# A change to a kernel

A Trainium2 kernel in raw Bass. Each change is traced through the code before it is run; then its result is given, and at the end why.

## The inputs

From the reference program:

~~~python
D_MODEL = 1024
BATCH = 1
SEQ = 256
DEPTH = 2
GRID_W = 64
CTX_LEN = 256
HEAD_DIM = 64
ROPE_PAIRS_PER_AXIS = HEAD_DIM // 4
ROPE_THETA = 10000.0
EPS = 1e-6
Q_BLOCK = 128
NA_HEADS = 8
WIN_ROWS = 8
WIN_COLS = 16
GQA_HEADS = 8
GQA_KV_HEADS = 2
NA_W = NA_HEADS * HEAD_DIM
GQA_Q_W = GQA_HEADS * HEAD_DIM
GQA_KV_W = GQA_KV_HEADS * HEAD_DIM
AB_SPLITS = [NA_W, 2 * NA_W, 3 * NA_W, 3 * NA_W + GQA_Q_W, 3 * NA_W + GQA_Q_W + GQA_KV_W]
AB_IN = 3 * NA_W + GQA_Q_W + 2 * GQA_KV_W
AB_OUT = NA_W + GQA_Q_W
DIFF_HEADS = D_MODEL // (2 * HEAD_DIM)
DIFF_W = DIFF_HEADS * 2 * HEAD_DIM
DIFF_IN = 3 * DIFF_W
N_EXPERTS = 64
TOP_K = 8
D_EXPERT = D_MODEL // 4
ROUTED_SCALE = 2.5
MOE_BLOCK = 128
N_EVEN = (DEPTH + 1) // 2
N_ODD = DEPTH // 2
kernel_name = 'hybrid_na_gqa_diffattn_moe_dit'
_drawn_inputs = setup_inputs
def setup_inputs(seed: int = 0) -> dict:
    key = jax.random.key(seed)
    keys = jax.random.split(key, 29)
    D, E, F = D_MODEL, N_EXPERTS, D_EXPERT
    def normal(i, shape, scale):
        return jax.random.normal(keys[i], shape, jnp.float32) * scale
    def gain(i, shape):
        return 1.0 + normal(i, shape, 0.05)
    return {
        'x': normal(0, (BATCH, SEQ, D), 1.0),
        'c': normal(1, (BATCH, D), 1.0),
        'ctx': normal(2, (BATCH, CTX_LEN, D), 1.0),
        'c_ctx': normal(3, (D,), 1.0),
        'ada_w': normal(4, (DEPTH, D, 6 * D), 0.5 * D ** -0.5),
        'ada_b': normal(5, (DEPTH, 6 * D), 0.02),
        'norm_mix': gain(6, (DEPTH, D)),
        'norm_ffn': gain(7, (DEPTH, D)),
        'ab_w_in': normal(8, (N_EVEN, D, AB_IN), D ** -0.5),
        'ab_w_out': normal(9, (N_EVEN, AB_OUT, D), AB_OUT ** -0.5),
        'na_rpb': normal(10, (N_EVEN, NA_HEADS, 2 * WIN_ROWS - 1, 2 * WIN_COLS - 1), 0.05),
        'gqa_q_gain': gain(11, (N_EVEN, HEAD_DIM)),
        'gqa_k_gain': gain(12, (N_EVEN, HEAD_DIM)),
        'diff_w_in': normal(13, (N_ODD, D, DIFF_IN), D ** -0.5),
        'diff_w_out': normal(14, (N_ODD, DIFF_W, D), DIFF_W ** -0.5),
        'diff_lq1': normal(15, (N_ODD, HEAD_DIM), 0.1),
        'diff_lk1': normal(16, (N_ODD, HEAD_DIM), 0.1),
        'diff_lq2': normal(17, (N_ODD, HEAD_DIM), 0.1),
        'diff_lk2': normal(18, (N_ODD, HEAD_DIM), 0.1),
        'diff_sub_gain': gain(19, (N_ODD, 2 * HEAD_DIM)),
        'router_w': normal(20, (DEPTH, D, E), D ** -0.5),
        'router_bias': normal(21, (DEPTH, E), 0.01),
        'expert_w_gate': normal(22, (DEPTH, E, D, F), D ** -0.5),
        'expert_w_up': normal(23, (DEPTH, E, D, F), D ** -0.5),
        'expert_w_down': normal(24, (DEPTH, E, F, D), F ** -0.5),
        'shared_w_gate': normal(25, (DEPTH, D, F), D ** -0.5),
        'shared_w_up': normal(26, (DEPTH, D, F), D ** -0.5),
        'shared_w_down': normal(27, (DEPTH, F, D), F ** -0.5),
        'final_norm': gain(28, (D,)),
    }
def setup_inputs(seed=0):
    import zlib
    import numpy as np
    out = dict(_drawn_inputs(seed))
    spreads = {}
    factors = {'na_rpb': 8.0,
     'gqa_q_gain': 5.254,
     'gqa_k_gain': 6.732,
     'diff_lk1': 2.781,
     'diff_lk2': 3.674,
     'diff_sub_gain': 3.006}
    for name, (base, spread) in spreads.items():
        noise = np.random.default_rng([zlib.crc32(name.encode()), seed]).standard_normal(out[name].shape)
        drawn = base * np.exp(spread * noise) if base else spread * noise
        out[name] = jnp.asarray(drawn.astype(out[name].dtype))
    for name, factor in factors.items():
        out[name] = (out[name] * factor).astype(out[name].dtype)
    return out
~~~

## The kernel

This version passes the check below. Parts that the changes do not touch are left out, as marked.

~~~python
from contextlib import ExitStack
import numpy as np
import concourse.bass as bass
from concourse import mybir
F32 = mybir.dt.float32
BF16 = mybir.dt.bfloat16
I32 = mybir.dt.int32
ALU = mybir.AluOpType
ACT = mybir.ActivationFunctionType
AX = mybir.AxisListType.X
P = 128
D = 1024
KD = D // P
# ... lines 14 to 34 left out
SLOTS = 128
BIG = 16384
# ... lines 37 to 53 left out
UNIT = 32
UNITS = SLOTS // UNIT
# ... lines 56 to 61 left out
        assert sorted(set(rank for rank, _ in units)) == list(range(E)) and len(units) == sum(caps)
        self.R = (len(units) + UNITS - 1) // UNITS
        self.U = self.R * UNITS
# ... lines 65 to 73 left out
        self.at = {rank: q for q, rank in enumerate(self.seq)}
# ... lines 75 to 100 left out
        places, at = {}, 0
# ... lines 102 to 108 left out
        places, width = self.places()
# ... lines 110 to 145 left out
    for half in range(2):
# ... lines 147 to 151 left out
    put("iota", np.tile(np.arange(512), (P, 1)))
# ... lines 153 to 173 left out
    put("tok_hi", np.tile(P * np.arange(TILES) - BIG, (P, 1)))
# ... lines 175 to 178 left out
class Stage:
    def __init__(self, core, name):
        self.core, self.nc, self.name, self.sems = core, core.nc, name, []
# ... lines 182 to 186 left out
    def sb(self, name, shape, dt=F32):
        return self.stack.enter_context(self.nc.sbuf_tensor(f"{self.name}_{name}", shape, dt))
    def sem(self, name):
        s = self.sem_stack.enter_context(self.nc.semaphore(f"{self.name}_{name}"))
        self.sems.append(s)
        return s
# ... lines 193 to 206 left out
        self.eng, self.sem, self.n = eng, sem, 0
# ... lines 208 to 211 left out
BLOCK = 512
STREAM = 4
AB_FIRST = 3
HEAD_LO, HEAD_HI = 7, 10
# ... lines 216 to 236 left out
    def feed(self, sp, upto, first, used=None):
# ... lines 238 to 250 left out
class Core:
    def __init__(self, nc, ctx, a):
        def sb(name, shape, dt=F32):
            return ctx.enter_context(nc.sbuf_tensor(name, shape, dt))
# ... lines 255 to 258 left out
        self.cols = sb("cols", [P, P])
# ... lines 260 to 266 left out
        self.ps = ctx.enter_context(nc.psum_tensor("ps", [P, 8, 512], F32))
# ... lines 268 to 270 left out
    def c(self, name):
        return self.const[:, CONST[name][0]:CONST[name][1]]
    def piece(self, i, n=1):
# ... lines 274 to 283 left out
        self.core, self.jobs, self.first = core, jobs, first
        self.sum_banks, self.col_banks = sum_banks, col_banks
        self.part = st.sb("part", [P, 2, BLOCK])
# ... lines 287 to 291 left out
        core, nc = self.core, self.core.nc
# ... lines 293 to 302 left out
        core, nc = self.core, self.core.nc
# ... lines 304 to 315 left out
    def dve_finish_layer(self, link, layer, mine=None):
        core, nc = self.core, self.core.nc
        per = BLOCK // P
        mine = mine or [b for l, b in self.jobs if l == layer]
        lo, hi = per * min(mine), per * (max(mine) + 1)
# ... lines 321 to 323 left out
        for which in range(2):
# ... lines 325 to 348 left out
        self.core, self.jobs, self.first, self.bank = core, jobs, first, bank
        part = st.sb("part", [P, 2, BLOCK])
        self.part = [part[:, 0, :], part[:, 1, :]] + [rows[:, i * BLOCK:(i + 1) * BLOCK] for i in range(2, PARTS)]
# ... lines 352 to 358 left out
        self.sums, self.turns = 0, 0
        self.rows = {l: rows[:, i * BLOCK:(i + 1) * BLOCK] for i, l in enumerate(self.layers)}
    def pe_sums(self, pe, n):
        core, nc = self.core, self.core.nc
# ... lines 363 to 367 left out
        self.sums = n + 1
# ... lines 369 to 380 left out
        at = 8 * self.of[layer].index(n)
# ... lines 382 to 386 left out
        core, nc = self.core, self.core.nc
        last, blocks = self.of[layer][-1], len(self.of[layer])
# ... lines 389 to 398 left out
        at, blocks = self.layers.index(layer), len(self.of[layer])
        dve.wait_ge(self.layer_turned, at + 1)
        mine = [self.jobs[n][1] for n in self.of[layer]]
        turned = self.core.ps[:, self.bank, 0:8 * blocks].rearrange("p (j n s) -> p j n s", j=4, s=STREAMS)
        runs = [(i, next((m for m in range(i, blocks) if m + 1 == blocks or mine[m + 1] != mine[m] + 1)) + 1)
                for i in range(blocks) if i == 0 or mine[i] != mine[i - 1] + 1]
        for lo, hi in runs:
# ... lines 406 to 410 left out
        for lo, hi in runs:
# ... lines 412 to 414 left out
        core, nc = self.core, self.core.nc
# ... lines 416 to 437 left out
        self.core, self.tiles = core, tiles
# ... lines 439 to 458 left out
MOD_BLOCKS = 6 * D // BLOCK
MOD_FIRST = 2 * D // BLOCK
# ... lines 461 to 468 left out
        turned, taken = st.sem("turned"), [st.sem("taken_dve"), st.sem("taken_act")]
        mod_ready = st.sem("mod_ready")
        part = st.sb("part", [P, BLOCK])
# ... lines 472 to 638 left out
        self.core, self.a, self.w = core, a, w
# ... lines 640 to 647 left out
        self.qk_ready, self.turned = st.sem("qk_ready"), st.sem("turned")
        self.taken = [st.sem("taken_dve"), st.sem("taken_act")]
# ... lines 650 to 669 left out
        core, nc = self.core, self.core.nc
        gain, sq, ss, sk, tmp, kdup = self.gain, self.sq, self.ss, self.sk, self.tmp, self.kdup
        q, k = self.w.qb, self.w.kvb[:, :, 0:GQA_KV * HEAD]
        link = Chain(dve, self.own)
# ... lines 674 to 721 left out
        summed, taken = st.sem("summed"), st.sem("taken")
# ... lines 723 to 798 left out
        turned, pT_ready, summed, out_done = st.sem("turned"), st.sem("pT_ready"), st.sem("summed"), st.sem("out_done")
# ... lines 800 to 802 left out
        rest = LateModulation(core, st, [(0, b) for b in range(MOD_FIRST, MOD_BLOCKS)] + [(1, b) for b in range(MOD_BLOCKS) if not HEAD_LO <= b < HEAD_HI],
                              core.stream.start["ada_rest"], 7, core.pool[:, 3, :])
# ... lines 805 to 970 left out
def project_out(core, layer, which_w, tiles, oT_at, r, sw, heads=None):
    nc = core.nc
    streams = sorted({t // 2 for t in tiles})
    NT, NS = len(tiles), len(streams)
    LAST = NT - 1
    ffn_gate = r.ffn_gate
# ... lines 977 to 983 left out
        summed, added, own = st.sem("summed"), st.sem("added"), st.sem("own")
        gates_in, ffn_gates_in = st.sem("gates_in"), st.sem("ffn_gates_in")
        turned, h_dve, h_act = st.sem("turned"), st.sem("h_dve"), st.sem("h_act")
# ... lines 987 to 1183 left out
class EvenBuffers:
    def __init__(self, core, stack):
        nc = core.nc
        def sb(name, shape):
            return stack.enter_context(nc.sbuf_tensor(name, shape, F32))
# ... lines 1189 to 1198 left out
class SharedWeights:
    def __init__(self, core, stack, a, layer):
        nc = core.nc
        def sb(name, shape):
            return stack.enter_context(nc.sbuf_tensor(f"{name}{layer}", shape, F32))
        self.a, self.layer = a, layer
        self.places, width = PLANS[layer].places()
        self.rw, self.bias, self.table = sb("rw", [P, KD, E]), sb("rbias", [P, E]), sb("table", [P, width])
# ... lines 1207 to 1219 left out
class Routing:
    def __init__(self, core, stack, a, layer, tiles, out):
        nc = core.nc
        NT = len(tiles)
        self.out = out
        self.layer, self.plan, self.tiles = layer, PLANS[layer], tiles
        self.streams = sorted({t // 2 for t in tiles})
        self.ffn_gate = stack.enter_context(nc.sbuf_tensor(f"ffn_gate{layer}", [P, len(self.streams), D], F32))
# ... lines 1228 to 1248 left out
def feed_forward(core, r, sw, final_norm):
    nc = core.nc
    plan, layer, tiles = r.plan, r.layer, r.tiles
    U, R, W = plan.U, plan.R, plan.W
    GU, DR = plan.gu_ring, plan.d_ring
    NT, t0 = len(tiles), tiles[0]
    T = NT * P
    EARLY = GU - 1 if GU > STREAM else GU
    LAG = EARLY - STREAM
    last = r.out is not None
    XS = RING - 1 if last else RING
    with Stage(core, f"ffn{layer}") as st:
# ... lines 1261 to 1270 left out
        hrow = core.piece(2, 2)
# ... lines 1272 to 1276 left out
        key, hits, caps = st.sb("key", [P, E]), st.sb("hits", [P, E]), st.sb("caps", [P, E])
# ... lines 1278 to 1291 stand in the diff
        part = st.sb("part", [P, 3, BATCH])
        gate = st.sb("gate", [P, plan.batches * BATCH])
        index = st.sb("index", [P, plan.batches * BATCH, 2], I32)
# ... lines 1295 to 1302 stand in the diff
        sg, hid = st.sb("sg", [P, 2, F]), st.sb("hid", [P, 2, F])
        hidT = st.sb("hidT", [P, 2, KF, SLOTS])
        shared_wgu = sw.wgu[:].rearrange("p k g f -> p (k g f)")
        if GU == STREAM:
            y = shared_wgu[:, 0:2 * D].rearrange("p (i d) -> p i d", i=2)
# ... lines 1308 to 1317 stand in the diff
            table_of = st.sb("table_of", [P, 1])
            back_ready, summed, gain_in, gained, stored = (
                st.sem(n) for n in ("back_ready", "summed", "gain_in", "gained", "stored"))
# ... lines 1321 to 1328 left out
        r.slots = wgu
# ... lines 1330 to 1334 left out
        pm_ready, v_ready, g_ready, g_taken = (st.sem(n) for n in ("pm_ready", "v_ready", "g_ready", "g_taken"))
        eid_sum, eid_ready, capd_ready, cap_sum = (st.sem(n) for n in ("eid_sum", "eid_ready", "capd_ready", "cap_sum"))
# ... lines 1337 to 1343 stand in the diff
# ... lines 1344 to 1353 left out
        hot_ready, info_sum, index_ready, own = (st.sem(n) for n in ("hot_ready", "info_sum", "index_ready", "own"))
        xa_turned, xb_turned, xa_ready, xb_ready = (st.sem(n) for n in ("xa_turned", "xb_turned", "xa_ready", "xb_ready"))
        gu_ready, silu_ready, hid_ready = st.sem("gu_ready"), st.sem("silu_ready"), st.sem("hid_ready")
        hid_turned, hidT_ready = st.sem("hid_turned"), st.sem("hidT_ready")
        down0_ready, down1_ready = st.sem("down0_ready"), st.sem("down1_ready")
        y0_ready, y1_ready = st.sem("y0_ready"), st.sem("y1_ready")
# ... lines 1360 to 1368 left out
        v_bank, g_bank = (lambda i: 2 + i // 2), (lambda i: 4 + i // 2)
        back = [(i, half) for i in range(NT) for half in range(2)]
        back_bank = lambda n: (1, 6, 3, 5)[n] if last else (1, 6)[n % 2]
        sh_bank = lambda i: 4 if i % 2 == 0 else 6 if last else 2
        gu_bank = lambda n: 0 if last else n % 2
        down_bank = lambda half: 1 if last else 2 + half
        x_bank = lambda half: 2 if last else 4 + half
        hid_bank, (info_bank, info_at) = (3, (3, F)) if last else (6, (7, 0))
        fb_x_bank, fb_place_bank, fb_hid_bank, (fb_info_bank, fb_info_at) = (2, 1, 1, (1, F)) if last else (4, 4, 6, (7, 0))
        sum_bank = lambda i, half: 4 + 2 * i + half
# ... lines 1379 to 1398 left out
        def pe_shared_gate_up(pe, i, lo=0, hi=KD):
            if i >= 2:
                pe.wait_ge(sh_hid, i - 1)
            for k in range(lo, hi):
                mm = nc.tensor.matmul(core.ps[:, i % 2, :], h(k, i), sw.wgu[:, k].rearrange("p g f -> p (g f)"),
                                      start=k == 0, stop=k == KD - 1)
            if hi == KD:
                mm.then_inc(sh_gu, 1)
# ... lines 1407 to 1529 left out
        def dve_info(dve, b, link):
            m = len(plan.batch_rounds(b))
            lo, hi = b * BATCH, b * BATCH + m
            dve.wait_ge(info_sum, b + 1)
            sums = core.ps[:, info_bank, info_at:info_at + 18 * m].rearrange("p (m c) -> p m c", c=18)
            mine = own_slots[:].rearrange("p (o c) -> p o c", o=1).to_broadcast([P, m, 16])
# ... lines 1536 to 1543 left out
            nc.vector.tensor_scalar(index[:, lo:hi, 1], part[:, 2, 0:m], float(TOP_K * BIG), None,
                                    ALU.add).then_inc(index_ready, 1)
        def pe_turn(pe, n, half):
# ... lines 1547 to 1551 left out
            elif n >= 1:
                pe.wait_ge(xb_ready if last else (xa_ready, xb_ready)[half], n)
            for k in range(4 * half, 4 * half + 4):
# ... lines 1555 to 1563 stand in the diff
                pe.wait_ge(xa_ready, c + 1)
            elif c >= 1:
                pe.wait_ge(xb_ready, c)
# ... lines 1567 to 1579 stand in the diff
                dve.wait_ge(gu_ready, 2 * (c // 2) - 2)
            nc.vector.tensor_copy(made_x(c, 0), core.ps[:, x_bank(0), :]).then_inc(xa_ready, 1)
        def act_take_made(act, c):
            act.wait_ge(xb_turned, c + 1)
            if c >= 4:
                act.wait_ge(gu_ready, 2 * (c // 2) - 2)
            nc.scalar.copy(made_x(c, 1), core.ps[:, x_bank(1), :]).then_inc(xb_ready, 1)
        def dve_pair_hot(dve, p):
# ... lines 1588 to 1590 left out
            where = place_u[:, :, p * 2 * UNITS:(p + 1) * 2 * UNITS]
# ... lines 1592 to 1618 stand in the diff
            if n >= 2:
                dve.wait_ge(gu_ready, n - 1)
            nc.vector.tensor_copy(xT[:, n % 2, 0:4, :].rearrange("p k c -> p (k c)"),
                                  core.ps[:, x_bank(0), :]).then_inc(xa_ready, 1)
        def act_take_x(act, n):
            act.wait_ge(xb_turned, n + 1)
            if n >= 2:
                act.wait_ge(gu_ready, n - 1)
            nc.scalar.copy(xT[:, n % 2, 4:8, :].rearrange("p k c -> p (k c)"),
                           core.ps[:, x_bank(1), :]).then_inc(xb_ready, 1)
# ... lines 1629 to 1635 stand in the diff
                if q in SPLIT:
# ... lines 1637 to 1679 left out
        def pe_down(pe, n, half):
            if half == 0:
# ... lines 1682 to 1691 stand in the diff
                                          wd_at(q % DR, half, k), start=k == 0, stop=k == KF - 1,
                                          skip_group_check=True, tile_position=(0, lo))
            mm.then_inc((down0_ready, down1_ready)[half], 1)
# ... lines 1695 to 1701 stand in the diff
            for i in range(NT):
                for half in range(2):
                    nc.tensor.matmul(core.ps[:, sum_bank(i, half), :], core.c("ident"),
                                     core.x[:, tiles[i], half * 512:(half + 1) * 512], start=True, stop=False,
                                     skip_group_check=True)
# ... lines 1707 to 1729 stand in the diff
                dve.wait_ge(scattered[n % 2], 16 * (n // 2))
            nc.vector.tensor_scalar(y[:, n % 2, 0:512], core.ps[:, down_bank(0), :], gate[:, n:n + 1], None,
                                    ALU.mult).then_inc(y0_ready, 1)
        def act_y(act, n):
# ... lines 1734 to 1736 left out
            nc.scalar.activation(y[:, n % 2, 512:D], core.ps[:, down_bank(1), :], ACT.Copy,
                                 scale=gate[:, n:n + 1]).then_inc(y1_ready, 1)
        def sums_of(i, half):
            return core.ps[:, sum_bank(i, half), :]
        def out_half(i, half):
            return core.xn[:, i, half * 512:(half + 1) * 512]
        def act_final_square(act, j):
            half, i = j // NT, j % NT
            act.wait_ge(summed, R + j)
            nc.scalar.activation(core.pool[:, 4, j * 512:(j + 1) * 512], sums_of(i, half), ACT.Square,
                                 accum_out=ss[:, half, i:i + 1]).then_inc(sq_ready, 1)
        def act_final_root(act, i):
            act.wait_ge(var_ready, i + 2)
            nc.scalar.activation(rs[:, 2, i:i + 1], rs[:, 1, i:i + 1], ACT.Sqrt).then_inc(root_ready, 1)
# ... lines 1751 to 1826 left out
        def fb_dve(dve, b, e, n, link):
            dve.wait_ge(fb_free, n + 1)
# ... lines 1829 to 1834 stand in the diff
# ... lines 1835 to 1837 left out
            nc.vector.tensor_copy(fb_sum[:, 0:3], core.ps[:, fb_info_bank, fb_info_at:fb_info_at + 3]).then_inc(own, 1)
            dve.wait_ge(own, link.n + 2 * n + 1)
            nc.vector.scalar_tensor_tensor(out=fb_sum[:, 3:4], in0=fb_sum[:, 2:3], scalar=float(TOP_K),
                                           in1=fb_sum[:, 0:1], op0=ALU.mult, op1=ALU.add).then_inc(own, 1)
# ... lines 1842 to 1847 left out
            nc.vector.tensor_copy(fb_xT.rearrange("p (h k) c -> p h (k c)", h=2),
                                  core.ps[:, fb_x_bank:fb_x_bank + 2, :]).then_inc(fb_xT_ready, 1)
# ... lines 1850 to 1855 left out
            if not last:
                nc.vector.tensor_scalar(rows, core.ps[:, 2:4, :], fb_sum[:, 1:2], None, ALU.mult).then_inc(fb_y_ready, 1)
                return
            nc.vector.scalar_tensor_tensor(out=rows, in0=core.ps[:, 2:4, :], scalar=fb_sum[:, 1:2],
# ... lines 1860 to 1866 stand in the diff
# ... lines 1867 to 1869 left out
        def fb_pe(pe, b, e, n):
            pe.wait_ge(fb_hot_ready, n + 1)
            for i in range(NT):
                mm = nc.tensor.matmul(core.ps[:, fb_info_bank, fb_info_at:fb_info_at + 3], fb_hot[:, i, :], fb_info[:, i, :], start=i == 0, stop=i == NT - 1)
            mm.then_inc(fb_summed, 1)
# ... lines 1875 to 1883 stand in the diff
                    mm = nc.tensor.transpose(core.ps[:, fb_x_bank + k // 4, (k % 4) * P:(k % 4 + 1) * P], xs[:, 0, k:D:KD],
# ... lines 1885 to 1902 left out
            if last:
                pe.wait_ge(fb_y_ready, n + 1)
# ... lines 1905 to 1911 stand in the diff
        bias_in, wgu_in, wd_in = sw.bias_in, sw.wgu_in, sw.wd_in
        with nc.Block(no_gpsimd_drain=True) as block:
            @block.sync
            def _(sp):
# ... lines 1916 to 1929 left out
                if not last:
                    for n in range(core.stream.start["ada1_head"], core.stream.end["ada1_head"]):
                        slot = n % STREAM
# ... lines 1933 to 1939 stand in the diff
# ... lines 1940 to 1964 left out
            def _(act):
                act_last_rows(act)
# ... lines 1967 to 1986 stand in the diff
                    act_take_made(act, 0)
                for i in range(1, NT):
                    act_shared_silu(act, i)
                if last:
                    act_take_made(act, 1)
# ... lines 1992 to 1994 left out
                for n in range(R):
# ... lines 1996 to 2003 stand in the diff
# ... lines 2004 to 2015 left out
            def _(dve):
                link = Chain(dve, own)
                info = slot_info
                pairs = NT // 2
                mine = own_slots[:].rearrange("p (s c) -> p s c", c=4)
# ... lines 2021 to 2053 left out
                nc.vector.tensor_scalar(pm[:], sw.t("unit"), one[:, 1:2], None, ALU.is_equal).then_inc(pm_ready, 1)
                dve.wait_ge(pm_ready, 1)
                link(nc.vector.tensor_tensor(caps[:], pm[:, U:W], sw.t("caps"), ALU.mult))
                link(nc.vector.tensor_reduce(one[:, 2:3], caps[:], AX, ALU.add))
                nc.vector.tensor_scalar(hits[0:E], core.c("ident")[0:E, 0:E], one[0:E, 2:3], None,
                                        ALU.mult).then_inc(capd_ready, 1)
                dve.wait_ge(eid_sum, 1)
# ... lines 2061 to 2076 stand in the diff
                                              ALU.is_gt)
                for i in range(0 if last else NT):
                    slot_j = info[:, i, :, 0:16].rearrange("p r (s c) -> p r s c", c=4)[:, :, :, 3]
# ... lines 2080 to 2090 stand in the diff
                    if c < 2:
                        for i in range(NT):
                            ins = nc.vector.tensor_tensor(g[i], g[i], cell[i][:, :, :, c], ALU.subtract)
# ... lines 2094 to 2104 left out
                base = sw.t("base").rearrange("p (o u) -> p o u", o=1).to_broadcast([P, NT, U])
                nc.vector.tensor_tensor(place_u[:], work_u[:], base, ALU.subtract).then_inc(scratch_free, 1)
                dve.wait_ge(scratch_free, 1)
# ... lines 2108 to 2113 stand in the diff
# ... lines 2114 to 2139 left out
                for n in range(R):
# ... lines 2141 to 2153 left out
                    elif not last and n + 1 < R:
                        dve_take_x(dve, n + 1)
                    if not last:
                        dve_take_hidden(dve, n)
# ... lines 2158 to 2164 stand in the diff
                        dve_info(dve, b, link)
# ... lines 2166 to 2181 left out
            def _(pe):
                pe.wait_ge(wgu_in, 32)
                part = 4 if NT > 2 else 1
# ... lines 2185 to 2204 left out
                nc.tensor.matmul(core.ps[0:1, 7, 384:384 + E], core.c("tok_lo")[0:E], pm[0:E, U:W], start=True,
                                 stop=True).then_inc(eid_sum, 1)
# ... lines 2207 to 2235 left out
                if last:
                    pe_shared_gate_up(pe, 0, part, KD // 2)
                    place_rows()
# ... lines 2239 to 2250 stand in the diff
                        turn_back(n)
                    pe.wait_ge(taken, 2 * NT - 1)
                    pe_shared_gate_up(pe, 1)
# ... lines 2254 to 2278 left out
                for n in range(R):
                    b = n // BATCH + 1
# ... lines 2281 to 2287 stand in the diff
                            pe_turn_hidden(pe, n)
# ... lines 2289 to 2322 left out
def combine_project(core, a, r, w):
    nc = core.nc
    COLS = BLOCK
# ... lines 2326 to 2329 left out
    with Stage(core, "mix1") as st:
# ... lines 2331 to 2339 left out
        turned, h_dve, h_act = st.sem("turned"), st.sem("h_dve"), st.sem("h_act")
        summed, kv_taken, q_taken = st.sem("summed"), st.sem("kv_taken"), st.sem("q_taken")
# ... lines 2342 to 2517 left out
        self.core, self.w, self.t, self.banks = core, w, t, banks
        self.rs = st.sb(f"head_rs{t}", [P, 3, DIFF_HEADS])
        self.rows = core.pool[:, 4, t * D:(t + 1) * D]
        self.var_ready, self.root_ready, self.inverse, self.rows_ready, self.turned = (
            st.sem(f"head_{n}{t}") for n in ("var", "root", "inverse", "rows", "turned"))
        self.taken = [st.sem(f"head_taken{t}_{half}") for half in range(2)]
# ... lines 2524 to 2535 left out
        for half in range(2):
# ... lines 2537 to 2542 left out
        for half in range(2):
# ... lines 2544 to 2559 left out
        self.core.nc.scalar.activation(out, src, ACT.Copy, scale=self.w.gain[:, 0:1]).then_inc(self.taken[half], 1)
    def wait_taken(self, eng):
        for half in range(2):
# ... lines 2563 to 2579 left out
        parts = [("q", 0, 0), ("k", 0), ("k", 1), ("k", 2), ("k", 3), ("q", 0, 1), ("k", 4), ("k", 5), ("k", 6), ("k", 7),
                 ("q", 1, 0), ("q", 1, 1)]
# ... lines 2582 to 2765 left out
class OddBuffers:
# ... lines 2767 to 2775 left out
    def turned(self, stack):
        def sb(name, shape):
            return stack.enter_context(self.nc.sbuf_tensor(name, shape, F32))
# ... lines 2779 to 2785 left out
        core = Core(nc, ctx, a)
# ... lines 2787 to 2822 left out
~~~

## The check

Each version is built for the chip and then run in the instruction-level simulator with its race detector on. The run must end, and the outputs must be finite and agree with the reference within bounds. A version can fail by a data race, a semaphore race, a deadlock, NaN or inf, wrong values, a read of memory that it has not written, or a refusal by the build. The simulator fills memory that was never written with NaN and refuses most reads of bytes that still belong to an earlier tile.

## Change 1, to the kernel above

~~~diff
--- before.py
+++ after.py
@@ -1278,14 +1278,14 @@
         one = st.sb("one", [P, 4])
         place, place_u = st.sb("place", [P, NT, E]), st.sb("place_u", [P, NT, U])
         if last:
-            slot_info = st.sb("slot_info", [P, NT, R, UNITS + 1])
+            slot_info = st.sb("slot_info", [P, NT, R, 3 * UNITS + 2], BF16)
         else:
             slot_info = st.sb("slot_info", [P, NT, R, 18], BF16)
         r.eid = st.sb("eid", [1, E], I32)
         longest = st.sb("longest", [P, 1], I32)
         if last:
             assert R % 2 == 0 and R // 2 % 2 == 0
-            onehot = st.sb("onehot", [P, NT, 2 * UNITS, UNIT])
+            onehot = st.sb("onehot", [P, NT, 2 * UNITS, UNIT], BF16)
         else:
             onehot = st.sb("onehot", [P, NT, BATCH * UNITS, UNIT], BF16)
         chosen = st.sb("chosen", [P, BATCH, 16])
@@ -1295,8 +1295,13 @@
         own_slots = st.sb("own_slots", [P, 16])
         xs = core.piece(2, 2)
         if last:
-            xT = core.pool[:, 3:5, :].rearrange("p i (k c) -> p i k c", k=KD)
-            fb_xT = core.pool[:, 3, 0:D].rearrange("p (k c) -> p k c", k=KD)
+            assert list(tiles) == [2, 3]
+            xT = [core.pool[:, 4, :].rearrange("p (k c) -> p k c", k=KD),
+                  core.x[:, 2:4, :].rearrange("p t c -> p (t c)").rearrange("p (k c) -> p k c", k=KD)]
+            fb_xT = core.pool[:, 4, 0:D].rearrange("p (k c) -> p k c", k=KD)
+            parts = core.pool[:, 2:4, :].rearrange("p i c -> p (i c)").bitcast(BF16)[:, 0:3 * NT * D]
+            parts = parts.rearrange("p (b i c) -> p b i c", b=3, i=NT)
+            rest = core.pool[:, 3, D:2 * D].rearrange("p (i c) -> p i c", i=2)
         else:
             xT = core.pool[:, 4, :].rearrange("p (i k c) -> p i k c", i=2, k=KD)
             fb_xT = xT[:, 0]
@@ -1308,10 +1313,19 @@
         else:
             y = core.x[:, 0:2, :]
         fb_hot = shared_wgu[:, 2 * D:2 * D + NT * SLOTS].rearrange("p (t c) -> p t c", t=NT)
+        if last:
+            at = 2 * D + NT * SLOTS
+            fb_hot16 = shared_wgu[:, at:at + NT * SLOTS // 2].bitcast(BF16).rearrange("p (t c) -> p t c", t=NT)
         fb_info, fb_sum, fb_at = st.sb("fb_info", [P, NT, 3]), st.sb("fb_sum", [P, 5]), st.sb("fb_at", [P, 2], I32)
         if last:
             tok = st.sb("tok", [P, plan.batches * BATCH])
-            back_hot = sw.rw[:].rearrange("p k e -> p (k e)").rearrange("p (i c) -> p i c", i=2)
+            back_flat = sw.rw[:].rearrange("p k e -> p (k e)")
+            back_hot = back_flat[:, 0:T].bitcast(BF16).rearrange("p (i c) -> p i c", i=2)
+            back_last = back_flat[:, T:2 * T]
+            y_flat = y.rearrange("p i d -> p (i d)")
+            y_parts = y_flat[:, 0:3 * D // 2].bitcast(BF16).rearrange("p (b d) -> p b d", b=3)
+            y_rest = y_flat[:, 3 * D // 2:2 * D]
+            y_last = core.pool[:, 4, 0:D]
             gain = core.pool[:, 3, D:2 * D]
             ss, rs = st.sb("ss", [P, 2, NT]), st.sb("rs", [P, 4, NT])
             sq_ready, var_ready, root_ready, inverse = (st.sem(n) for n in ("sq", "var", "root", "inverse"))
@@ -1337,7 +1351,8 @@
         mask_u_ready, placed_u, scratch_free = (st.sem(n) for n in ("mask_u_ready", "placed_u", "scratch_free"))
         turned, taken = st.sem("turned"), st.sem("taken")
         if last:
-            token_ready = st.sem("token_ready")
+            rest1, cast1, parts_ready = st.sem("rest1"), st.sem("cast1"), st.sem("parts_ready")
+            gated, y_cast, y_rest1, y_cast1 = (st.sem(n) for n in ("gated", "y_cast", "y_rest1", "y_cast1"))
         else:
             rows_out = st.sem("rows_out")
         sh_gu, sh_silu, sh_hid, sh_turned, sh_hidT, sh_down, sh_scaled = (
@@ -1555,9 +1570,27 @@
                 mm = nc.tensor.transpose(core.ps[:, x_bank(half), (k % 4) * P:(k % 4 + 1) * P], xs[:, s, k:D:KD],
                                          core.c("ident"))
             mm.then_inc((xa_turned, xb_turned)[half], 1)
+        def row_part(b, n):
+            i, half = back[n]
+            return parts[:, b, i, half * 512:(half + 1) * 512]
+        def act_row_high(act, n):
+            act.wait_ge(turned, n + 1)
+            nc.scalar.copy(row_part(0, n), core.ps[:, back_bank(n), :]).then_inc(taken, 1)
+        def act_row_mid(act, n):
+            act.wait_ge(rest1, n + 1)
+            nc.scalar.copy(row_part(1, n), rest[:, n % 2, :]).then_inc(cast1, 1)
+        def dve_row_rest(dve, n):
+            dve.wait_ge(taken, n + 1)
+            if n >= 2:
+                dve.wait_ge(parts_ready, n - 1)
+            nc.vector.tensor_tensor(rest[:, n % 2, :], core.ps[:, back_bank(n), :], row_part(0, n),
+                                    ALU.subtract).then_inc(rest1, 1)
+        def dve_row_low(dve, n):
+            dve.wait_ge(cast1, n + 1)
+            nc.vector.tensor_tensor(row_part(2, n), rest[:, n % 2, :], row_part(1, n), ALU.subtract).then_inc(parts_ready, 1)
         def pe_make_x(pe, c, half):
             if c == 0:
-                pe.wait_ge(taken, 2 * NT)
+                pe.wait_ge(parts_ready, 2 * NT)
                 pe.wait_ge(scratch_free, 1)
             pe.wait_ge(hot_ready, c // 2 + 1)
             if half == 1:
@@ -1567,13 +1600,14 @@
             for j in range(2):
                 k = 4 * (c % 2) + 2 * half + j
                 for i in range(NT):
-                    mm = nc.tensor.matmul(core.ps[:, x_bank(half), 2 * j * P:2 * (j + 1) * P], hrow[:, i, k:D:KD],
-                                          onehot[:, i].rearrange("p u s -> p (u s)"), start=i == 0, stop=i == NT - 1,
-                                          skip_group_check=True)
+                    for b in range(3):
+                        mm = nc.tensor.matmul(core.ps[:, x_bank(half), 2 * j * P:2 * (j + 1) * P], parts[:, b, i, k:D:KD],
+                                              onehot[:, i].rearrange("p u s -> p (u s)"), start=i == 0 and b == 0,
+                                              stop=i == NT - 1 and b == 2, skip_group_check=True)
             mm.then_inc((xa_turned, xb_turned)[half], 1)
         def made_x(c, half):
             k = 4 * (c % 2) + 2 * half
-            return xT[:, c // 2 % 2, k:k + 2, :].rearrange("p k c -> p (k c)")
+            return xT[c // 2 % 2][:, k:k + 2, :].rearrange("p k c -> p (k c)")
         def dve_take_made(dve, c):
             dve.wait_ge(xa_turned, c + 1)
             if c >= 4:
@@ -1592,27 +1626,28 @@
             nc.vector.tensor_tensor(onehot[:], where.rearrange("p t (u o) -> p t u o", o=1).to_broadcast([P, NT, 2 * UNITS, UNIT]),
                                     core.c("iota")[:, 0:UNIT].rearrange("p (t u o) -> p t u o", t=1, u=1)
                                     .to_broadcast([P, NT, 2 * UNITS, UNIT]), ALU.is_equal).then_inc(hot_ready, 1)
+        COLS = 3 * UNITS + 2
         def pe_pair_info(pe, p):
             pe.wait_ge(hot_ready, p + 1)
             if p == 0:
-                pe.wait_ge(g_taken, NT // 2)
-                pe.wait_ge(token_ready, 1)
+                pe.wait_ge(rest1, 2 * NT)
             else:
                 pe.wait_ge(index_ready, p)
             for m in range(2):
                 for i in range(NT):
-                    at = info_at + (UNITS + 1) * m
-                    mm = nc.tensor.matmul(core.ps[:, info_bank, at:at + UNITS + 1],
+                    at = info_at + COLS * m
+                    mm = nc.tensor.matmul(core.ps[:, info_bank, at:at + COLS],
                                           onehot[:, i, m * UNITS:(m + 1) * UNITS, :].rearrange("p u s -> p (u s)"),
                                           slot_info[:, i, 2 * p + m, :], start=i == 0, stop=i == NT - 1)
             mm.then_inc(info_sum, 1)
         def dve_pair_info(dve, p, link):
             dve.wait_ge(info_sum, p + 1)
-            sums = core.ps[:, info_bank, info_at:info_at + 2 * (UNITS + 1)].rearrange("p (m c) -> p m c", m=2)
-            mine = own_slots[:, 0:UNITS].rearrange("p (o c) -> p o c", o=1).to_broadcast([P, 2, UNITS])
-            link(nc.vector.tensor_tensor(chosen[:, 0:2, 0:UNITS], sums[:, :, 0:UNITS], mine, ALU.mult))
-            link(nc.vector.tensor_reduce(gate[:, 2 * p:2 * p + 2], chosen[:, 0:2, 0:UNITS], AX, ALU.add))
-            nc.vector.tensor_scalar(tok[:, 2 * p:2 * p + 2], sums[:, :, UNITS], float(BIG), None, ALU.add).then_inc(index_ready, 1)
+            sums = core.ps[:, info_bank, info_at:info_at + 2 * COLS].rearrange("p (m c) -> p m c", m=2)
+            mine = own_slots[:, 0:3 * UNITS].rearrange("p (o c) -> p o c", o=1).to_broadcast([P, 2, 3 * UNITS])
+            link(nc.vector.tensor_tensor(chosen[:, 0:2, 0:3 * UNITS], sums[:, :, 0:3 * UNITS], mine, ALU.mult))
+            link(nc.vector.tensor_reduce(part[:, 0, 0:2], sums[:, :, 3 * UNITS:COLS], AX, ALU.add))
+            nc.vector.tensor_reduce(gate[:, 2 * p:2 * p + 2], chosen[:, 0:2, 0:3 * UNITS], AX, ALU.add)
+            nc.vector.tensor_scalar(tok[:, 2 * p:2 * p + 2], part[:, 0, 0:2], float(BIG), None, ALU.add).then_inc(index_ready, 1)
             dve.wait_ge(index_ready, p + 1)
         def dve_take_x(dve, n):
             dve.wait_ge(xa_turned, n + 1)
@@ -1629,7 +1664,7 @@
         def x_of(n, k, lo, width):
             if last:
                 at = (n % 2) * P + lo
-                return xT[:, n // 2 % 2, k, at:at + width]
+                return xT[n // 2 % 2][:, k, at:at + width]
             return xT[:, n % 2, k, lo:lo + width]
         def pe_gate_up(pe, n):
             for q in plan.begins(n):
@@ -1682,10 +1717,11 @@
                 for q in plan.begins(n):
                     pe.wait_ge(d_in[q % DR], 16 * (q // DR) + 16)
                 pe.wait_ge(hidT_ready, n + 1)
-            if last and half == 1:
-                pe.wait_ge(y0_ready, n + 1)
+            if last:
+                if n >= 1 or half == 1:
+                    pe.wait_ge(gated, 2 * n + half)
             elif n >= 1:
-                pe.wait_ge(y1_ready if last else (y0_ready, y1_ready)[half], n)
+                pe.wait_ge((y0_ready, y1_ready)[half], n)
             for k in range(KF):
                 for q, lo, width in plan.tiles(n):
                     mm = nc.tensor.matmul(core.ps[lo:lo + width, down_bank(half), :], hidT[:, n % 2, k, lo:lo + width],
@@ -1695,7 +1731,8 @@
         def dve_back_hot(dve, n):
             if n >= 2:
                 dve.wait_ge(summed, n - 1)
-            nc.vector.tensor_scalar(back_hot[:, n % 2, :], core.c("iota")[:, 0:T], tok[:, n:n + 1], None,
+            out = back_last if n == R - 1 else back_hot[:, n % 2, :]
+            nc.vector.tensor_scalar(out, core.c("iota")[:, 0:T], tok[:, n:n + 1], None,
                                     ALU.is_equal).then_inc(back_ready, 1)
         def pe_residual(pe):
             pe.wait_ge(sh_added, NT)
@@ -1707,23 +1744,52 @@
         def pe_sum(pe, n, lo=0, hi=2 * NT):
             if lo == 0:
                 pe.wait_ge(back_ready, n + 1)
-                pe.wait_ge(y0_ready, n + 1)
-            if lo <= NT < hi:
-                pe.wait_ge(y1_ready, n + 1)
+            if n == R - 1:
+                pe.wait_ge(gated, 2 * n + (hi + NT - 1) // NT)
+            else:
+                if lo == 0:
+                    pe.wait_ge(y0_ready, n + 1)
+                if lo <= NT < hi:
+                    pe.wait_ge(y1_ready, n + 1)
             for half, i in [(m // NT, m % NT) for m in range(lo, hi)]:
-                mm = nc.tensor.matmul(core.ps[:, sum_bank(i, half), :], back_hot[:, n % 2, i * P:(i + 1) * P],
-                                      y[:, n % 2, half * 512:(half + 1) * 512], start=False, stop=n == R - 1,
-                                      skip_group_check=True)
-                if n == R - 1 or half == 1 and i == NT - 1:
+                if n == R - 1:
+                    mm = nc.tensor.matmul(core.ps[:, sum_bank(i, half), :], back_last[:, i * P:(i + 1) * P],
+                                          y_last[:, half * 512:(half + 1) * 512], start=False, stop=True, skip_group_check=True)
                     mm.then_inc(summed, 1)
+                    continue
+                for b in range(3):
+                    mm = nc.tensor.matmul(core.ps[:, sum_bank(i, half), :], back_hot[:, n % 2, i * P:(i + 1) * P],
+                                          y_parts[:, b, half * 512:(half + 1) * 512], start=False, stop=False,
+                                          skip_group_check=True)
+                if half == 1 and i == NT - 1:
+                    mm.then_inc(summed, 1)
+        def y_part(b, half):
+            return y_parts[:, b, half * 512:(half + 1) * 512]
         def dve_gated_y(dve, n, half):
             dve.wait_ge((down0_ready, down1_ready)[half], n + 1)
-            if half == 0 and n >= 2:
-                dve.wait_ge(summed, n - 1)
             cols = slice(half * 512, (half + 1) * 512)
-            nc.vector.scalar_tensor_tensor(out=y[:, n % 2, cols], in0=core.ps[:, down_bank(half), :],
-                                           scalar=gate[:, n:n + 1], in1=r.ffn_gate[:, 0, cols], op0=ALU.mult,
-                                           op1=ALU.mult).then_inc((y0_ready, y1_ready)[half], 1)
+            out = y_rest
+            if n == R - 1:
+                out = y_last[:, cols]
+            elif half == 1:
+                dve.wait_ge(y0_ready, n + 1)
+            elif n >= 1:
+                dve.wait_ge(y1_ready, n)
+            nc.vector.scalar_tensor_tensor(out=out, in0=core.ps[:, down_bank(half), :], scalar=gate[:, n:n + 1],
+                                           in1=r.ffn_gate[:, 0, cols], op0=ALU.mult, op1=ALU.mult).then_inc(gated, 1)
+        def act_y_high(act, n, half):
+            act.wait_ge(gated, 2 * n + half + 1)
+            nc.scalar.copy(y_part(0, half), y_rest).then_inc(y_cast, 1)
+        def dve_y_rest(dve, n, half):
+            dve.wait_ge(y_cast, 2 * n + half + 1)
+            nc.vector.tensor_tensor(y_rest, y_rest, y_part(0, half), ALU.subtract).then_inc(y_rest1, 1)
+        def act_y_mid(act, n, half):
+            act.wait_ge(y_rest1, 2 * n + half + 1)
+            nc.scalar.copy(y_part(1, half), y_rest).then_inc(y_cast1, 1)
+        def dve_y_low(dve, n, half):
+            dve.wait_ge(y_cast1, 2 * n + half + 1)
+            nc.vector.tensor_tensor(y_part(2, half), y_rest, y_part(1, half), ALU.subtract).then_inc(
+                (y0_ready, y1_ready)[half], 1)
         def dve_y(dve, n):
             dve.wait_ge(down0_ready, n + 1)
             if n >= 2:
@@ -1829,6 +1895,8 @@
             slots = core.c("iota")[:, bass.ds(b * SLOTS, SLOTS)]
             for i in range(NT):
                 nc.vector.tensor_scalar(fb_hot[:, i, :], slots, place[:, i, bass.ds(e, 1)], None, ALU.is_equal)
+                if last:
+                    nc.vector.tensor_scalar(fb_hot16[:, i, :], slots, place[:, i, bass.ds(e, 1)], None, ALU.is_equal)
                 for c in range(2):
                     nc.vector.tensor_copy(fb_info[:, i, c:c + 1], vg[:, i, c, bass.ds(e, 1)])
                 ins = nc.vector.tensor_scalar(fb_info[:, i, 2:3], core.c("tok_lo"), core.c("tok_hi")[:, i:i + 1], None,
@@ -1860,7 +1928,7 @@
                                            in1=r.ffn_gate[:, 0, :].rearrange("p (h c) -> p h c", h=2), op0=ALU.mult,
                                            op1=ALU.mult).then_inc(fb_y_ready, 1)
             dve.wait_ge(fb_index, n + 1)
-            nc.vector.tensor_scalar(back_hot[:, 0, :], core.c("iota")[:, 0:T], fb_sum[:, 4:5], None,
+            nc.vector.tensor_scalar(back_last, core.c("iota")[:, 0:T], fb_sum[:, 4:5], None,
                                     ALU.is_equal).then_inc(fb_back, 1)
             dve.wait_ge(fb_back_sum, n + 1)
             dve.sem_inc(fb_free, 1)
@@ -1875,9 +1943,10 @@
             if last:
                 for k in range(KD):
                     for i in range(NT):
-                        mm = nc.tensor.matmul(core.ps[:, fb_x_bank + k // 4, (k % 4) * P:(k % 4 + 1) * P],
-                                              hrow[:, i, k:D:KD], fb_hot[:, i, :], start=i == 0, stop=i == NT - 1,
-                                              skip_group_check=True)
+                        for piece in range(3):
+                            mm = nc.tensor.matmul(core.ps[:, fb_x_bank + k // 4, (k % 4) * P:(k % 4 + 1) * P],
+                                                  parts[:, piece, i, k:D:KD], fb_hot16[:, i, :], start=i == 0 and piece == 0,
+                                                  stop=i == NT - 1 and piece == 2, skip_group_check=True)
             else:
                 pe.wait_ge(fb_in, 16 * n + 16)
                 for k in range(KD):
@@ -1905,7 +1974,7 @@
                 pe.wait_ge(fb_back, n + 1)
                 for i in range(NT):
                     for half in range(2):
-                        mm = nc.tensor.matmul(core.ps[:, sum_bank(i, half), :], back_hot[:, 0, i * P:(i + 1) * P],
+                        mm = nc.tensor.matmul(core.ps[:, sum_bank(i, half), :], back_last[:, i * P:(i + 1) * P],
                                               y[:, 0, half * 512:(half + 1) * 512], start=False, stop=True,
                                               skip_group_check=True)
                 mm.then_inc(fb_back_sum, 1)
@@ -1933,7 +2002,7 @@
                         sp.wait_ge(gu_ready, plan.last(E - GU + (slot - E) % GU) + 1)
                         core.stream.feed(sp, n + 1, core.stream.start["ada1_head"])
                 if last:
-                    sp.wait_ge(gu_ready, R - 2)
+                    sp.wait_ge(parts_ready, 2 * NT)
                     sp.dma_start(gain, final_norm.rearrange("(o d) -> o d", o=1).to_broadcast([P, D])).then_inc(gain_in, 16)
                 further(sp, over, None, lambda b, e, n: fb_sp(sp, b, e, n))
                 if last:
@@ -1967,20 +2036,24 @@
                 act_last_take(act)
                 act.wait_ge(vg_turned, 1)
                 nc.scalar.copy(vgT[:], core.ps[:, 6, 0:NT * P]).then_inc(vgT_ready, 1)
-                if last:
-                    act.wait_ge(g_ready, 1)
-                    nc.scalar.copy(slot_info[:, :, :, 0:UNITS], core.ps[:, g_bank(0), 0:NT * U]
-                                   .rearrange("p (t r s) -> p t r s", t=NT, s=UNITS)).then_inc(g_taken, 1)
-                for b in range(0 if last else NT // 2):
+                for b in range(NT // 2):
                     act.wait_ge(g_ready, b + 1)
                     nc.scalar.copy(gates_u[:, 2 * b:2 * b + 2, :].rearrange("p t u -> p (t u)"),
                                    core.ps[:, g_bank(2 * b), 0:2 * U]).then_inc(g_taken, 1)
                 act_shared_silu(act, 0)
-                for n, (i, half) in enumerate(back):
+                if last:
+                    act_row_high(act, 0)
+                    act_row_high(act, 1)
+                    for n in range(2, 2 * NT):
+                        act_row_mid(act, n - 2)
+                        act_row_high(act, n)
+                    for n in range(2 * NT - 2, 2 * NT):
+                        act_row_mid(act, n)
+                for n, (i, half) in enumerate([] if last else back):
                     act.wait_ge(turned, n + 1)
                     nc.scalar.copy(hrow[:, i, half * 512:(half + 1) * 512],
                                    core.ps[:, back_bank(n), :]).then_inc(taken, 1)
-                    if half == 1 and not last:
+                    if half == 1:
                         act.wait_ge(taken, n + 1)
                         act.dma_start(r.h_rows[i * P:(i + 1) * P, :], hrow[:, i, :]).then_inc(rows_out, 16)
                 if last:
@@ -1996,8 +2069,13 @@
                     if n >= 1 and not last:
                         act_y(act, n - 1)
                     act_silu(act, n)
-                    if last and n + 2 < R:
-                        act_take_made(act, n + 2)
+                    if last and n < R - 1:
+                        act_y_high(act, n, 0)
+                        if n + 2 < R:
+                            act_take_made(act, n + 2)
+                        act_y_mid(act, n, 0)
+                        act_y_high(act, n, 1)
+                        act_y_mid(act, n, 1)
                     elif not last and n + 1 < R:
                         act_take_x(act, n + 1)
                 if not last:
@@ -2061,16 +2139,13 @@
                 nc.vector.tensor_copy(r.eid[:], core.ps[0:1, 7, 384:384 + E]).then_inc(eid_ready, 1)
                 link(nc.vector.memset(own_slots[:], 0.0))
                 for s in range(UNITS):
-                    nc.vector.memset(own_slots[s * UNIT:(s + 1) * UNIT, s:s + 1] if last else
+                    nc.vector.memset(own_slots[s * UNIT:(s + 1) * UNIT, 3 * s:3 * s + 3] if last else
                                      mine[s * UNIT:(s + 1) * UNIT, s, :], 1.0)
-                for i in range(NT if last else 0):
-                    nc.vector.tensor_scalar(info[:, i, :, UNITS], core.c("tok_hi")[:, i:i + 1].to_broadcast([P, R]),
-                                            core.c("tok_lo"), None, ALU.add).then_inc(token_ready, 1)
-                for i in range(0 if last else NT):
-                    nc.vector.tensor_copy(info[:, i, :, 16], core.c("tok_hi")[:, i:i + 1].to_broadcast([P, R]))
-                    ins = nc.vector.tensor_copy(info[:, i, :, 17], core.c("tok_lo").to_broadcast([P, R]))
-                if not last:
-                    link(ins)
+                at = (COLS if last else 18) - 2
+                for i in range(NT):
+                    nc.vector.tensor_copy(info[:, i, :, at], core.c("tok_hi")[:, i:i + 1].to_broadcast([P, R]))
+                    ins = nc.vector.tensor_copy(info[:, i, :, at + 1], core.c("tok_lo").to_broadcast([P, R]))
+                link(ins)
                 dve.wait_ge(v_ready, 1)
                 v = core.ps[:, 2:2 + pairs, 0:2 * U]
                 ins = nc.vector.tensor_scalar(mask_u[:].rearrange("p (b t) u -> p b (t u)", t=2), v, 0.5, None,
@@ -2080,11 +2155,10 @@
                     src = core.ps[:, v_bank(i), (i % 2) * U:(i % 2 + 1) * U].rearrange("p (r s) -> p r s", s=UNITS)
                     ins = nc.vector.tensor_scalar(slot_j, src, -1.0, None, ALU.add)
                 ins.then_inc(mask_u_ready, 1)
-                if not last:
-                    dve.wait_ge(g_taken, NT // 2)
+                dve.wait_ge(g_taken, NT // 2)
                 g = [gates_u[:, i, :].rearrange("p (r s) -> p r s", s=UNITS) for i in range(NT)]
-                cell = [] if last else [info[:, i, :, 0:16].rearrange("p r (s c) -> p r s c", c=4) for i in range(NT)]
-                for c in range(0 if last else 3):
+                cell = [info[:, i, :, 0:at].rearrange("p r (s c) -> p r s c", s=UNITS) for i in range(NT)]
+                for c in range(3):
                     for i in range(NT):
                         ins = nc.vector.tensor_copy(cell[i][:, :, :, c], g[i])
                     link(ins)
@@ -2108,6 +2182,13 @@
                 if last:
                     dve_pair_hot(dve, 0)
                     dve_shared_hidden(dve, 0)
+                    dve_row_rest(dve, 0)
+                    dve_row_rest(dve, 1)
+                    for n in range(2, 2 * NT):
+                        dve_row_low(dve, n - 2)
+                        dve_row_rest(dve, n)
+                    for n in range(2 * NT - 2, 2 * NT):
+                        dve_row_low(dve, n)
                     dve_take_made(dve, 0)
                     dve_shared_hidden(dve, 1)
                     dve_take_made(dve, 1)
@@ -2158,7 +2239,13 @@
                     if last:
                         dve_gated_y(dve, n, 0)
                         dve_back_hot(dve, n)
+                        if n < R - 1:
+                            dve_y_rest(dve, n, 0)
+                            dve_y_low(dve, n, 0)
                         dve_gated_y(dve, n, 1)
+                        if n < R - 1:
+                            dve_y_rest(dve, n, 1)
+                            dve_y_low(dve, n, 1)
                     if last and n % 2 == 1 and n + 1 < R:
                         dve_pair_info(dve, (n + 1) // 2, link)
                     if ahead and not last:
@@ -2239,12 +2326,11 @@
                     pe_shared_gate_up(pe, 0, KD // 2)
                     for n in range(2 * NT):
                         turn_back(n)
-                    pe.wait_ge(taken, 1)
-                    pe_shared_gate_up(pe, 1, 0, 3)
+                    pe.wait_ge(rest1, 1)
+                    pe_shared_gate_up(pe, 1, 0, 6)
                     pe_make_x(pe, 0, 0)
-                    pe_shared_gate_up(pe, 1, 3, 6)
+                    pe_shared_gate_up(pe, 1, 6)
                     pe_make_x(pe, 0, 1)
-                    pe_shared_gate_up(pe, 1, 6)
                     pe_make_x(pe, 1, 0)
                 else:
                     for n in range(2 * NT):
@@ -2281,7 +2367,7 @@
                     ahead = n % BATCH == 0 and b < plan.batches
                     pe_gate_up(pe, n)
                     if last:
-                        if n == 1:
+                        if n == 0:
                             pe_residual(pe)
                         if n == R - 1:
                             pe_sum(pe, n - 1, 0, 1)
~~~

### Trace

1. The diff, hunk by hunk.
 - `slot_info` (last) becomes bf16 with 14 columns; `onehot` becomes bf16.
 - `xT` becomes two views, `core.pool[:, 4, :]` and `core.x[:, 2:4, :]`. `fb_xT` is at pool[4, 0:D]; `parts` and `rest` are in pool[2:4].
 - New names: `fb_hot16`, `back_flat`, `back_hot` (bf16), `back_last`, `y_parts`, `y_rest`, `y_last` (pool[4, 0:D]).
 - `token_ready` goes; `rest1`, `cast1`, `parts_ready`, `gated`, `y_cast`, `y_rest1`, `y_cast1` come.
 - Row split functions are added. `pe_make_x` does three matmuls per tile into bank 2. `made_x` and `x_of` index a list.
 - Pair info has 14 columns in bank 3. `pe_down` waits `gated`.
 - `dve_back_hot`, `pe_sum` and `dve_gated_y` treat round R-1 apart; y split functions are added.
 - The fallback uses `fb_hot16`, `parts` and `back_last`.
 - The gain DMA waits `parts_ready`. The ACT, DVE and PE orders change; `pe_residual` moves from n == 1 to n == 0.

2. Sizes. A pool slot is 2D = 2048 fp32 words. pool[2:4] is 4096 words, or 8192 bf16; 3*NT*D = 6144 bf16 = 3072 words. `parts` therefore covers pool[2] and pool[3, 0:1024], and `rest` covers pool[3, 1024:2048] as two 512-word slots: disjoint. `y_parts` takes words 0..1535 of y and `y_rest` takes 1536..2047: disjoint. `fb_hot16` takes words 2304..2431 of the 4096 in `shared_wgu`, after `fb_hot`. `back_flat` has KD*E = 512 words: `back_hot` 0..255, holding 2*256 bf16, and `back_last` 256..511. All fit.

3. Row split, n = 0..3. ACT runs high0, high1, mid0, high2, mid1, high3, mid2, mid3. DVE runs rest0, rest1, low0, rest2, low1, rest3, low2, low3. rest0 needs `taken` 1; mid0 needs `rest1` 1; low0 needs `cast1` 1; rest2 needs `taken` 3 (high2 follows mid0 only) and `parts_ready` 1 from low0. mid3 needs `rest1` 4. No cycle appears. Slot n%2 of `rest` is rewritten only after low(n-2), which itself waited for mid(n-2). Every reader is covered.

4. PSUM in this phase. The back banks are 1, 6, 3, 5. `pe_shared_gate_up(pe, 1, 0, 6)` writes bank 1 after `pe.wait_ge(rest1, 1)`, and rest(0) follows ACT's `taken`, so both readers of bank 1 are finished. Pair info 0 writes bank 3 after `rest1` 4. `pe_make_x` writes bank 2 for both halves, with `xa_ready` and `xb_ready` between them. These close.

5. Slot info. The `at` columns are 12 and 13, holding hi and lo. hi is -16384 or -16256 (127*128), exact in bf16; lo is 0..127, exact. An empty slot sums to 0 and gives 16384, outside iota 0..255. `own_slots` sets columns 3s..3s+2, matching the (s c) layout with c = 3. Gates go in as three bf16 pieces, each subtracted from `g` before the next, so precision holds. `slot_info` is finished on DVE through `link` before `hot_ready`. `chosen` is linked and the `part` reduce is linked before their readers. Both matmul operands are bf16, as are both in `pe_make_x`.

6. Does `pe_residual` at n == 0 read `core.x` tiles 2 and 3 before xT[1] overwrites them? Chunk c = 2 is the first with c//2%2 = 1; its copies wait `xa_turned` 3 and `xb_turned` 3, which PE raises in make_x(2, ·). The Trainium skill ("TensorE: Matmul & The Clock Gate") says matmuls start and complete in program order, so the copy is safe if make_x(2) is issued after the residual. That call and the place of the `sh_added` increments stand in omitted lines, so this is undecided from the print. Banks 4..7 are guarded by `sh_added`.

7. The gain DMA writes pool[3, D:2D] after `parts_ready` 4, when the last low has read `rest`. Closed.

8. Round loop of y. gated(n, 0) waits `y1_ready` n, ACT high waits `gated` 2n+1, DVE rest waits `y_cast` 2n+1, mid waits `y_rest1`, low waits `y_cast1`. For n = 0, `gated` goes 1, 2; half 1 waits `y0_ready` 1 before it rewrites `y_rest`. `pe_down(n, 1)` in bank 1 waits `gated` 2n+1, and `pe_down(n, 0)` waits 2n. Counts agree. Whether `pe_sum(n-1)` precedes `pe_down(n, 0)`, protecting the single `y_parts`, lies in omitted PE lines.

9. Round R-1 writes `y_last = core.pool[:, 4, 0:D]`. Does that hit live xT[0], which is pool[4]? The assert `R % 2 == 0 and R // 2 % 2 == 0` makes R a multiple of 4, so rounds R-2 and R-1 read xT[1]. The last reads of xT[0], at R-3, precede `down0_ready` R on the in-order PE. The write is safe.

10. Who writes pool[4] while `y_last` is still read? `act_final_square` writes `core.pool[:, 4, j * 512:(j + 1) * 512]` after `act.wait_ge(summed, R + j)`. Count `summed`: rounds 0..R-2 give one each at `half == 1 and i == NT - 1`, so R-1. In round R-1 each m gives one: m = 0 makes R, m = 1 makes R+1, m = 2 makes R+2, m = 3 makes R+3.

11. By hand for the last round. m = 0 is (half 0, i 0) and m = 1 is (half 0, i 1); both read `y_last[:, 0:512]` = pool[4, 0:512]. Square j = 0 is released at `summed` = R, after m = 0 alone, and writes pool[4, 0:512]. Matmul m = 1 streams exactly those words as its moving operand. Square j = 1 waits R+1 and writes pool[4, 512:1024], which m = 2 and m = 3 (half 1) read afterwards.

12. Could something else order them? The square's input is a different PSUM bank from m = 1's output. The square waits only for `summed` R, which m = 0 raised; m = 1's own increment brings R+1, which is not awaited. `gated` orders only the producer of `y_last`. Before the change the last y was read from the separate `y` buffer, so pool[4] was free scratch here. Omitted ACT lines might hold an additional wait, but a wait for later sums would make the staircase R + j pointless; none is printed. The Trainium skill ("Architecture — The Big Picture") says the engines run in parallel and synchronize only through semaphores.

13. Remaining place: the fallback. `fb_xT` in pool[4, 0:D] is written after PE sums issued later than the main sums, so it is ordered. `back_last` is rewritten only after `fb_index`; its guard is partly omitted.

14. Weighing. The split chains, banks and sizes close. Two PE orders, for the residual and for `y_parts`, rest on omitted lines and look natural. The fault met on every schedule is ACT's square output on pool[4, 0:512] against the second final-sum matmul's read of `y_last`. It should be reported by the race detector before any value is compared. The forecast is a data race in SBUF.

Verdict before the run: it fails with a data race (chance of passing: 8 in 100).

### Result

The version failed with a data race.

~~~text
RaceCondition: Single-core race (core 0)
WRITE(pool) without proper synchronization with prior op READ(pool) which is PE instruction #5640, but this WRITE is only synchronized with PE instructions through #5639.
Prior Instruction I-18184 :  PE Matmult out=[dt.float32@ps_set+3072:[[4096, 128], [1, 512]]] in=[dt.float32@pool_set+8192:[[10240, 128], [1, 512]], dt.float32@rw1_set+384:[[512, 128], [1, 128]]] start_tensor_calc=False stop_tensor_calc=True tile_size=(128, 128) tile_position=(0, 0)  update:S[ffn1_summed]++1
Current Instruction I-14191 : ACT Activation wait:S[ffn1_summed]>=28 out=[dt.float32@pool_set+8192:[[10240, 128], [1, 512]], dt.float32@ffn1_ss_set:[[4, 128], [1, 1]]] in=[dt.float32@ps_set+2048:[[4096, 128], [1, 512]], 0, 1, 0] func=ActivationFunctionType.Square  update:S[ffn1_sq]++1
~~~

## Trying a fix

Step 11 found it: PE #5640 is m = 1, reading pool+8192, and the square waiting for `ffn1_summed` 28 (R) is j = 0. Square j = 1 has the same fault. A repair must give each square words already read; rotating the slots keeps every wait.

~~~diff
--- before.py
+++ after.py
@@ -1810,5 +1810,6 @@
             half, i = j // NT, j % NT
             act.wait_ge(summed, R + j)
-            nc.scalar.activation(core.pool[:, 4, j * 512:(j + 1) * 512], sums_of(i, half), ACT.Square,
+            at = (j + NT) % (2 * NT) * 512
+            nc.scalar.activation(core.pool[:, 4, at:at + 512], sums_of(i, half), ACT.Square,
                                  accum_out=ss[:, half, i:i + 1]).then_inc(sq_ready, 1)
         def act_final_root(act, i):
~~~

Squares 0 and 1 now write pool[4, 1024:2048], whose xT[0] readers ended before round R-1. Square 2 writes 0:512 after count R+2, square 3 writes 512:1024 after R+3, when all their readers have completed. No count or space changes. The squares' elementwise output is likely scratch, but an omitted reader by position would break. A later fault in the final normalisation or in the values may still have been hidden. Chance of passing: 85 in 100.

The patched version passed the check.

The run confirms that the rotated slots end the race; the patched version was not run on a chip. It cures the fault and gives up no overlap or part of the change. "A repair must give each square words already read" is too strong: waiting for the later readers, or a free buffer elsewhere, would also do. That the squares' elementwise output is scratch was a guess at left-out lines, which the pass supports.

## Why change 1 failed

The deciding rule is in the Trainium skill ("Architecture — The Big Picture"): engines run in parallel and synchronize only through semaphores. A count raised by one matmul says nothing of the next. Before the change the last `y` lay outside `core.pool`, so the same early write hit nothing that the sums needed. With the change a chip could feed squares into the final sum; this was not run.

The trace in hindsight. Steps 10 and 11 decided it, and the message confirms both. The doubt in step 12, whether an omitted wait orders the pair, is settled by the message. Step 1 lists `back_hot` among the new names, but that name stood before the change. Step 6 left the call of `pe_make_x` for chunk 2 and the place of the `sh_added` increments to omitted lines, and step 8 the order of `pe_sum` against `pe_down`. The patched version keeps all of these and passes the simulator. Step 13 closed `fb_xT` as ordered on calls that are not printed, so it was a guess.

To carry over. When a buffer is moved into memory that a later stage uses as scratch, compare each scratch write's semaphore count with the last instruction, on any engine, that reads that range, particularly where each matmul of a group raises the semaphore by one.
